# A change to a kernel

A Trainium2 kernel in Tile for eight cores. Each change is traced through the code before it is run; then its result is given, and at the end why.

## The inputs

From the reference program:

~~~python
D_MODEL = 2048
BATCH = 1
SEQ = 512
DEPTH = 1
CHUNK = 64
Q_BLOCK = 128
HEAD_DIM = 128
N_HEADS_DIFF = D_MODEL // 256
DIFF_QK_DIM = HEAD_DIM // 2
N_HEADS_FOX = D_MODEL // 256
WIDTH_DIFF = N_HEADS_DIFF * HEAD_DIM
WIDTH_FOX = N_HEADS_FOX * HEAD_DIM
D_IN_PROJ = 3 * WIDTH_DIFF + 3 * WIDTH_FOX + N_HEADS_FOX
D_FF = 4 * D_MODEL
EPS = 1e-6
OFF_QA = WIDTH_DIFF
OFF_KA = 2 * WIDTH_DIFF
OFF_VA = 3 * WIDTH_DIFF
OFF_QB = 3 * WIDTH_DIFF + WIDTH_FOX
OFF_KB = 3 * WIDTH_DIFF + 2 * WIDTH_FOX
OFF_VB = 3 * WIDTH_DIFF + 3 * WIDTH_FOX
kernel_name = "hybrid_diff_fox_gated_block"
_drawn_inputs = setup_float32
def setup_float32(seed: int = 0) -> dict:
    key = jax.random.key(0)
    ks = jax.random.split(key, 24)
    f32 = jnp.float32
    def dense(k, fan_in, fan_out):
        return jax.random.normal(k, (DEPTH, fan_in, fan_out), f32) * fan_in ** -0.5
    def gain(k, n):
        return 1.0 + 0.05 * jax.random.normal(k, (DEPTH, n), f32)
    def small(k, n, scale=0.01):
        return scale * jax.random.normal(k, (DEPTH, n), f32)
    return {
        "x": jax.random.normal(ks[0], (BATCH, SEQ, D_MODEL), f32),
        "norm_mix": gain(ks[1], D_MODEL),
        "w_in": dense(ks[2], D_MODEL, D_IN_PROJ),
        "b_forget": 2.0 + 0.5 * jax.random.normal(ks[3], (DEPTH, N_HEADS_FOX), f32),
        "qnorm_diff": gain(ks[4], DIFF_QK_DIM),
        "knorm_diff": gain(ks[5], DIFF_QK_DIM),
        "lambda_q1": small(ks[6], DIFF_QK_DIM, 0.1),
        "lambda_k1": small(ks[7], DIFF_QK_DIM, 0.1),
        "lambda_q2": small(ks[8], DIFF_QK_DIM, 0.1),
        "lambda_k2": small(ks[9], DIFF_QK_DIM, 0.1),
        "subln_diff": gain(ks[10], HEAD_DIM),
        "qnorm_fox": gain(ks[11], HEAD_DIM),
        "knorm_fox": gain(ks[12], HEAD_DIM),
        "w_branch_diff": dense(ks[13], WIDTH_DIFF, D_MODEL),
        "w_branch_fox": dense(ks[14], WIDTH_FOX, D_MODEL),
        "w_gate": dense(ks[15], D_MODEL, 2 * D_MODEL),
        "b_gate": small(ks[16], 2 * D_MODEL),
        "w_out": dense(ks[17], D_MODEL, D_MODEL),
        "norm_mlp": gain(ks[18], D_MODEL),
        "w_mlp_up": dense(ks[19], D_MODEL, D_FF),
        "w_mlp_down": dense(ks[20], D_FF, D_MODEL),
    }
def setup_float32(seed=0):
    import zlib
    import numpy as np
    out = dict(_drawn_inputs(seed))
    spreads = {}
    factors = {'qnorm_diff': 3.07,
     'lambda_q1': 132.872,
     'lambda_k2': 166.166,
     'qnorm_fox': 6.37,
     'knorm_fox': 7.322,
     'b_gate': 24.169,
     'lambda_k1': 4.879}
    for name, (base, spread) in spreads.items():
        noise = np.random.default_rng([zlib.crc32(name.encode()), seed]).standard_normal(out[name].shape)
        drawn = base * np.exp(spread * noise) if base else spread * noise
        out[name] = __import__('jax').numpy.asarray(drawn.astype(out[name].dtype))
    for name, factor in factors.items():
        out[name] = (out[name] * factor).astype(out[name].dtype)
    return out
def setup_inputs():
    return {k: jnp.asarray(v).astype(jnp.bfloat16) for k, v in setup_float32(0).items()}
~~~

## The kernel

This version passes the check below.

~~~python
import heapq
from concourse import mybir
import concourse.bass as bass
from concourse.masks import make_identity
ALL = [list(range(8))]
BF = mybir.dt.bfloat16
F32 = mybir.dt.float32
ALU = mybir.AluOpType
AF = mybir.ActivationFunctionType
AX = mybir.AxisListType
EPS = 1e-6
NEG = -1.0e30
SYNC = mybir.DependencyInfo(mybir.DependencyClass.Sync, mybir.DependencyReason.DATA)
def input_shard_spec():
    c = ("core_a", "core_b", "hbm")
    return {
        "x": (None, None, c),
        "norm_mix": (None, c),
        "norm_mlp": (None, c),
        "w_branch_diff": (None, None, c),
        "w_branch_fox": (None, None, c),
        "w_out": (None, None, c),
        "w_mlp_up": (None, None, c),
        "w_mlp_down": (None, c, None),
    }
class Pipe:
    def __init__(self):
        self.now = 0.0
        self.heap = []
        self.n = 0
        self.free = {"A": 0.0, "D": 0.0, "P": 0.0}
    def op(self, e, cost, t):
        self.free[e] = max(self.free[e], t) + cost
        return self.free[e] + 130
    def add(self, gen, ready=None):
        heapq.heappush(self.heap, (self.now if ready is None else ready, self.n, gen))
        self.n += 1
    def step(self, until=None):
        while self.heap and (until is None or self.heap[0][0] <= until):
            ready, _, gen = heapq.heappop(self.heap)
            self.now = max(self.now, ready)
            r = next(gen, None)
            if r is not None:
                self.now += r[0]
                self.add(gen, r[1])
    def mm(self, cost, fn):
        self.step(self.now)
        fn()
        self.now += cost
def kernel(tc, ins, outs):
    nc = tc.nc
    ET = mybir.EngineType
    with (
        tc.manual_schedule(engines={ET.PE, ET.DVE, ET.Activation, ET.Pool, ET.SP}),
        tc.sbuf_pool(name="big", bufs=1) as big,
        tc.sbuf_pool(name="cst", bufs=1) as cst,
        tc.sbuf_pool(name="wk", bufs=1) as wk,
        tc.psum_pool(name="ps", bufs=1) as ps,
    ):
        emit(tc, nc, ins, outs[0], big, cst, wk, ps)
def emit(tc, nc, ins, out, big, cst, wk, ps):
    V, A, P, T, S = nc.vector, nc.scalar, nc.gpsimd, nc.tensor, nc.sync
    def after(inst, earlier):
        tc.add_manual_dep(inst.ins, earlier.ins.name, SYNC, reason="load order")
    w_d = big.tile([128, 16, 385], BF, name="w_d", offset=0)
    w_f = big.tile([128, 16, 384], BF, name="w_f", offset=12320)
    wg = [big.tile([128, 16, 256], BF, name=f"wg{i}", offset=24608 + 8192 * i) for i in range(2)]
    hT = big.tile([128, 8, 2, 512], BF, name="hT", offset=40992)
    orv = [[big.tile([128, 8, 256], BF, name=f"orv{b}{h}", offset=57376 + 4096 * (2 * b + h)) for h in range(2)] for b in range(2)]
    mrv = [[big.tile([128, 8, 256], BF, name=f"mrv{h}{m}", offset=73760 + 4096 * (2 * h + m)) for m in range(2)] for h in range(2)]
    wb = big.tile([128, 16, 256], BF, name="wb", offset=90144)
    wo = big.tile([128, 16, 256], BF, name="wo", offset=98336)
    wu = big.tile([128, 16, 1024], BF, name="wu", offset=106528)
    def psa(nm):
        return ps.tile([128, 512], F32, name=nm, tag="a", bufs=4)
    def pstr(nm):
        return ps.tile([128, 1024], BF, name=nm, tag="tr", bufs=2)
    def pspv(nm):
        return ps.tile([128, 512], F32, name=nm, tag="pv", bufs=2)
    def gather(cc, sem, dst, src, pat="R p f -> S p R f"):
        inc = cc.remote_dma_broadcast_einops(dst, src, remote_sem=sem, repeat=pat)
        cc.wait_inc(sem, inc, acquire=[dst])
    xn = cst.tile([128, 4, 256], BF, name="xn")
    small = cst.tile([128, 2], BF, name="small")
    xsrc = ins["x"][0].rearrange("(t p) c -> p t c", p=128)
    A.dma_start(out=xn[:, 0:2, :], in_=xsrc[:, 0:2, :])
    A.dma_start(out=small[:], in_=ins["norm_mix"][0].rearrange("(k p) -> p k", p=128))
    A.dma_start(out=xn[:, 2:4, :], in_=xsrc[:, 2:4, :])
    pid = nc.sync.partition_id()
    pidv = nc.vector.partition_id()
    wgsrc = ins["w_gate"][0].rearrange("(k p) c -> p k c", p=128)
    def load_gate(b, k0, k1):
        return S.dma_start(out=wg[b][:, k0:k1, :], in_=wgsrc[:, k0:k1, bass.ds(pid * 256 + 2048 * b, 256)])
    load_gate(0, 0, 4)
    load_gate(0, 4, 8)
    wfl = ins["w_in"][0].rearrange("(k p) c -> p k c", p=128)
    ident = cst.tile([128, 128], BF, name="ident")
    make_identity(nc, ident[:])
    ssr = cst.tile([128, 8, 4], F32, name="ssr")
    c1 = tc.collective(
        replica_groups=ALL,
        shared_outs=[ssr[:], hT[:]] + [o[:] for b in orv for o in b] + [m[:] for h in mrv for m in h],
        sems=13,
    )
    cc = c1.__enter__()
    sems = list(cc.sems)
    ones = cst.tile([128, 128], F32, name="ones")
    P.memset(ones[:], 1.0)
    onesb = cst.tile([128, 128], BF, name="onesb")
    P.memset(onesb[:], 1.0)
    expo = cst.tile([128, 4], F32, name="expo")
    P.memset(expo[:], -0.5)
    E = cst.tile([128, 512], F32, name="E")
    P.iota(E[:], pattern=[[1, 512]], base=-384, channel_multiplier=-1, allow_small_or_imprecise_dtypes=True)
    g1 = cst.tile([128, 2], F32, name="g1")
    V.tensor_copy(out=g1[:], in_=small[:])
    warm = psa("warm")
    def warmup(n):
        for _ in range(n):
            T.matmul(warm[:, 0:128], lhsT=ident[:], rhs=ident[:], start=True, stop=True)
    warmup(12)
    xT = cst.tile([128, 2, 512], BF, name="xT")
    hs = [wk.tile([128, 2, 128], BF, name=f"hs{t}") for t in range(4)]
    ss = cst.tile([128, 4], F32, name="ss")
    junk = wk.tile([128, 256], F32, name="junk")
    pth = [ps.tile([128, 1024], BF, name=f"pth{t}", tag="tr" if t < 2 else "pv", bufs=2) for t in range(4)]
    hops = []
    for t in range(4):
        for k in range(2):
            T.transpose(pth[t][:, k * 128 : (k + 1) * 128], xn[:, t, k * 128 : (k + 1) * 128], ident[:])
        hops.append(V.tensor_tensor(out=hs[t][:], in0=pth[t][:, 0:256].rearrange("p (k f) -> p k f", k=2), in1=g1[:].unsqueeze(2).to_broadcast([128, 2, 128]), op=ALU.mult))
        sq_last = A.activation(out=junk[:], in_=xn[:, t, :], func=AF.Square, accum_out=ss[:, t : t + 1])
    wg0_last = load_gate(0, 8, 16)
    after(wg0_last, hops[0])
    for t in range(4):
        gather(cc, sems.pop(0), hT[:, :, :, t * 128 : (t + 1) * 128], hs[t][:], "R p k f -> S p R k f")
        if t == 0:
            gather(cc, sems.pop(0), ssr[:], ss[:])
    for t in range(4):
        V.tensor_copy(out=xT[:, :, t * 128 : (t + 1) * 128], in_=pth[t][:, 0:256].rearrange("p (k f) -> p k f", k=2))
    warmup(16)
    chain = []
    def load(o, i, depth=3):
        d = S.dma_start(out=o, in_=i)
        if len(chain) >= depth:
            after(d, chain[-depth])
        chain.append(d)
        return d
    sm2 = cst.tile([128, 12], BF, name="sm2")
    lamv = cst.tile([128, 4, 64], BF, name="lamv")
    def col(name):
        return ins[name][0].rearrange("(p o) -> p o", o=1)
    bgs = ins["b_gate"][0].rearrange("(b k p) -> p b k", p=128, b=2)
    little = []
    for b in range(2):
        little.append((sm2[:, 8 + 2 * b : 10 + 2 * b], lambda b=b: bgs[:, b, bass.ds(pid * 2, 2)]))
    little.append((sm2[:, 5:6], lambda: ins["b_forget"][:, bass.ds(pid, 1)].broadcast_to([128, 1])))
    for j, nm in ((0, "qnorm_diff"), (1, "knorm_diff")):
        little.append((sm2[0:64, j : j + 1], lambda nm=nm: col(nm)))
        little.append((sm2[64:128, j : j + 1], lambda nm=nm: col(nm)))
    for j, nm in ((2, "qnorm_fox"), (3, "knorm_fox"), (4, "subln_diff")):
        little.append((sm2[:, j : j + 1], lambda nm=nm: col(nm)))
    for j, nm in enumerate(("lambda_q1", "lambda_k1", "lambda_q2", "lambda_k2")):
        little.append((lamv[:, j, :], lambda nm=nm: ins[nm].broadcast_to([128, 64])))
    little.append((sm2[:, 6:8], lambda: ins["norm_mlp"][0].rearrange("(k p) -> p k", p=128)))
    for k0 in (0, 8):
        d = load_gate(1, k0, k0 + 8)
        after(d, wg0_last)
        chain.append(d)
    load(w_d[:, :, 384:385], wfl[:, :, bass.ds(pid + 6144, 1)])
    for k0 in range(0, 16, 4):
        for s in range(3):
            load(w_d[:, k0 : k0 + 4, s * 128 : (s + 1) * 128], wfl[:, k0 : k0 + 4, bass.ds(pid * 128 + 1024 * s, 128)], depth=5)
            if k0 + s < 3:
                o, i = little.pop(0)
                S.dma_start(out=o, in_=i())
    for o, i in little[:7]:
        S.dma_start(out=o, in_=i())
    del little[:7]
    for k0 in (0, 8):
        for s in range(3):
            if little:
                o, i = little.pop(0)
                S.dma_start(out=o, in_=i())
            load(w_f[:, k0 : k0 + 8, s * 128 : (s + 1) * 128], wfl[:, k0 : k0 + 8, bass.ds(pid * 128 + 3072 + 1024 * s, 128)])
    load(wb[:, 0:8, :], ins["w_branch_diff"][0].rearrange("(k p) c -> p k c", p=128))
    load(wb[:, 8:16, :], ins["w_branch_fox"][0].rearrange("(k p) c -> p k c", p=128))
    wosrc = ins["w_out"][0].rearrange("(k p) c -> p k c", p=128)
    for k0 in (0, 8):
        load(wo[:, k0 : k0 + 8, :], wosrc[:, k0 : k0 + 8, :])
    wusrc = ins["w_mlp_up"][0].rearrange("(k p) c -> p k c", p=128)
    def load_up(k0):
        return load(wu[:, k0 : k0 + 2, :], wusrc[:, k0 : k0 + 2, :], depth=2)
    for k0 in range(0, 16, 2):
        load_up(k0)
    M = cst.tile([128, 128], BF, name="M")
    P.memset(M[:], 0.0)
    P.affine_select(out=M[:], in_=M[:], pattern=[[-1, 128]], compare_op=ALU.is_ge, fill=NEG, base=0, channel_multiplier=1)
    U = cst.tile([128, 128], F32, name="U")
    P.memset(U[:], -1.0)
    P.affine_select(out=U[:], in_=U[:], pattern=[[1, 128]], compare_op=ALU.is_ge, fill=0.0, base=0, channel_multiplier=-1)
    sl8 = cst.tile([128, 8], F32, name="sl8")
    for h in range(8):
        P.memset(sl8[:, h : h + 1], 2.0 ** -(h + 1))
    nsl = cst.tile([128, 1], F32, name="nsl")
    V.tensor_copy(out=nsl[:], in_=sl8[:, bass.ds(pidv, 1)])
    A.activation(out=E[:], in_=E[:], func=AF.Abs, scale=nsl[:])
    V.tensor_scalar(out=E[:], in0=E[:], scalar1=-1.0, scalar2=None, op0=ALU.mult)
    V.memset(E[0:64, 448:512], NEG)
    vx = cst.tile([128, 4], F32, name="vx")
    V.tensor_reduce(out=vx[:], in_=ssr[:].rearrange("p r t -> p t r"), axis=AX.X, op=ALU.add)
    V.tensor_scalar(out=vx[:], in0=vx[:], scalar1=1.0 / 2048, scalar2=EPS, op0=ALU.mult, op1=ALU.add)
    r1 = cst.tile([128, 4], F32, name="r1")
    P.tensor_tensor(out=r1[:], in0=vx[:], in1=expo[:], op=ALU.pow)
    evx = cst.tile([128, 4], F32, name="evx")
    V.tensor_scalar(out=evx[:], in0=vx[:], scalar1=EPS, scalar2=None, op0=ALU.mult)
    rhb = cst.tile([128, 4], BF, name="rhb")
    V.tensor_copy(out=rhb[:], in_=r1[:])
    rlo = cst.tile([128, 4], F32, name="rlo")
    V.tensor_tensor(out=rlo[:], in0=r1[:], in1=rhb[:], op=ALU.subtract)
    rd = wk.tile([128, 2, 4, 128], BF, name="rd", tag="rd", bufs=1)
    for j, r in enumerate((rhb, rlo)):
        V.tensor_tensor(out=rd[:, j], in0=ident[:].unsqueeze(1).to_broadcast([128, 4, 128]), in1=r[:].unsqueeze(2).to_broadcast([128, 4, 128]), op=ALU.mult)
    R1 = cst.tile([128, 512], F32, name="R1")
    gz = [big.tile([128, 2, 2, 256], F32, name=f"gz{m}", offset=139296 + 4096 * m) for m in range(2)]
    def gate_evac(b, m, pg, h0=0, h1=2):
        pv, rv = (a[:].rearrange("p (h f) -> p h f", h=2)[:, h0:h1] for a in (pg, R1))
        V.tensor_tensor(out=gz[m][:, h0:h1, b, :], in0=pv, in1=rv, op=ALU.mult)
    pg = [psa(f"pgd{m}") for m in range(2)]
    for t in range(4):
        for k0, k1 in ((0, 8), (8, 16)) if t == 0 else ((0, 16),):
            for m in range(2):
                for k in range(k0, k1):
                    T.matmul(pg[m][:, t * 128 : (t + 1) * 128], lhsT=wg[0][:, k, m * 128 : (m + 1) * 128], rhs=hT[:, k // 2, k % 2, t * 128 : (t + 1) * 128], start=(k == 0), stop=(k == 15))
        if t == 2:
            pR = pspv("pR")
            for j in range(2):
                T.matmul(pR[:], lhsT=onesb[:], rhs=rd[:, j].rearrange("p t f -> p (t f)"), start=(j == 0), stop=(j == 1))
            A.copy(out=R1[:], in_=pR[:])
    for m in range(2):
        gate_evac(0, m, pg[m])
    def fox_gate(m, pgf, h0, h1):
        def one(k):
            c0, c1 = 256 * h0, 256 * h1
            T.matmul(pgf[:, c0:c1], lhsT=wg[1][:, k, m * 128 : (m + 1) * 128], rhs=hT[:, k // 2, k % 2, c0:c1], start=(k == 0), stop=(k == 15))
        return [(131 * (h1 - h0), lambda k=k: one(k)) for k in range(16)]
    def run(todo, n):
        for cost, fn in todo[:n]:
            pipe.mm(cost, fn)
        del todo[:n]
    pipe = Pipe()
    pgf = psa("pgf0")
    run(fox_gate(0, pgf, 0, 2), 16)
    gate_evac(1, 0, pgf)
    hb = cst.tile([128, 4], F32, name="hb")
    V.tensor_scalar(out=hb[:], in0=sm2[:, 8:12], scalar1=0.5, scalar2=None, op0=ALU.mult)
    def tanh(b, m):
        g = gz[m][:, :, b, :]
        A.activation(out=g, in_=g, func=AF.Tanh, bias=hb[:, 2 * b + m : 2 * b + m + 1], scale=0.5)
    for b, m in ((0, 0), (0, 1), (1, 0)):
        tanh(b, m)
    sf = cst.tile([128, 12], F32, name="sf")
    gq = cst.tile([128, 2], F32, name="gq")
    gsub = cst.tile([128, 1], F32, name="gsub")
    neglam = cst.tile([128, 1], F32, name="neglam")
    lsum = cst.tile([128, 2], F32, name="lsum")
    lexp = cst.tile([128, 2], F32, name="lexp")
    V.tensor_copy(out=sf[:, 5:6], in_=sm2[:, 5:6])
    def small_vectors():
        V.tensor_copy(out=sf[:, 0:5], in_=sm2[:, 0:5])
        V.tensor_scalar(out=gq[:, 0:1], in0=sf[:, 0:1], scalar1=sf[:, 1:2], scalar2=64.0**-0.5, op0=ALU.mult, op1=ALU.mult)
        V.tensor_scalar(out=gq[:, 1:2], in0=sf[:, 2:3], scalar1=sf[:, 3:4], scalar2=128.0**-0.5, op0=ALU.mult, op1=ALU.mult)
        V.tensor_scalar(out=gsub[:], in0=sf[:, 4:5], scalar1=0.8 * 128.0**0.5, scalar2=None, op0=ALU.mult)
        small_vec.append(1)
        yield 0, pipe.op("D", 500, pipe.now) + 1500
        ljunk = wk.tile([128, 64], F32, name="ljunk")
        for j in range(2):
            V.tensor_tensor_reduce(out=ljunk[:], in0=lamv[:, 2 * j, :], in1=lamv[:, 2 * j + 1, :], scale=1.0, scalar=0.0, op0=ALU.mult, op1=ALU.add, accum_out=lsum[:, j : j + 1])
        A.activation(out=lexp[:], in_=lsum[:], func=AF.Exp)
        V.tensor_scalar(out=neglam[:], in0=lexp[:, 1:2], scalar1=lexp[:, 0:1], scalar2=-0.2, op0=ALU.subtract, op1=ALU.add)
        V.tensor_copy(out=sf[:, 6:8], in_=sm2[:, 6:8])
        small_done.append(1)
        yield 0, pipe.op("D", 700, pipe.now)
    small_done, small_vec = [], []
    kT = [cst.tile([128, 512], BF, name=f"kT{b}") for b in range(2)]
    vv = [[cst.tile([128, 128], BF, name=f"v{b}{t}") for t in range(4)] for b in range(2)]
    os_ = [[cst.tile([128, 256], BF, name=f"os{b}{h}") for h in range(2)] for b in range(2)]
    cb = cst.tile([128, 512], F32, name="cb")
    osem = {(b, h): sems.pop(0) for b in range(2) for h in range(2)}
    def softmax(lg, bias, n, p, s):
        nl = wk.tile([128, 512], F32, name="nl", bufs=3)
        nm = wk.tile([128, 1], F32, name="nm", bufs=4)
        V.tensor_tensor_reduce(out=nl[:, 0:n], in0=lg, in1=bias, scale=-1.0, scalar=3.0e38, op0=ALU.add, op1=ALU.min, accum_out=nm[:])
        A.activation(out=p, in_=nl[:, 0:n], func=AF.Exp, bias=nm[:], scale=-1.0, accum_out=s)
    y = cst.tile([128, 4], F32, name="y")
    cb_done = []
    o_left = {(b, h): 2 for b in range(2) for h in range(2)}
    pv = [1] * 2
    def forget():
        ya = wk.tile([128, 4], F32, name="ya")
        ydum = wk.tile([128, 4], F32, name="ydum")
        A.activation(out=ya[:], in_=y[:], func=AF.Abs)
        A.activation(out=ya[:], in_=ya[:], func=AF.Exp, scale=-1.0)
        A.activation(out=ya[:], in_=ya[:], func=AF.Ln, bias=1.0)
        A.activation(out=ydum[:], in_=y[:], func=AF.Tanh)
        lf = wk.tile([128, 4], F32, name="lf")
        V.scalar_tensor_tensor(out=lf[:], in0=y[:], scalar=0.0, in1=ya[:], op0=ALU.min, op1=ALU.subtract)
        nx = wk.tile([128, 4], F32, name="nx")
        V.memset(nx[:, 0:1], 0.0)
        for t in range(1, 4):
            V.tensor_tensor(out=nx[:, t : t + 1], in0=nx[:, t - 1 : t], in1=lf[:, t - 1 : t], op=ALU.subtract)
        ul = wk.tile([128, 512], F32, name="ul", tag="rd", bufs=1)
        for t in range(4):
            P.tensor_scalar(out=ul[:, t * 128 : (t + 1) * 128], in0=U[:], scalar1=lf[:, t : t + 1], scalar2=nx[:, t : t + 1], op0=ALU.mult, op1=ALU.add)
        x = pipe.op("A", 1600, pipe.op("A", 200, pipe.now))
        x = pipe.op("P", 1600, pipe.op("D", 700, x))
        pipe.free["A"] += 1280
        yield 0, x + 80
        while not pv:
            yield 0, pipe.now + 200
        pc = pspv("pcum")
        T.matmul(pc[:], lhsT=ones[:], rhs=ul[:], start=True, stop=True)
        A.copy(out=cb[:], in_=pc[:])
        pipe.op("A", 480, pipe.now + 1200)
        cb_done.append(1)
        yield 1050, pipe.now
    def attention(b, t, pq):
        n = (t + 1) * 128
        ns, w = (4, 64) if b == 0 else (2, 128)
        sq = wk.tile([128, 4 * 65], F32, name="sq", bufs=4)
        sqv = sq[:, 0 : ns * (w + 1)].rearrange("p (s w) -> p s w", s=ns)
        P.tensor_copy(out=sqv[:, :, w], in_=evx[:, t : t + 1].to_broadcast([128, ns]))
        yield 0, 0
        A.activation(out=sqv[:, :, 0:w], in_=pq[:, 0:256].rearrange("p (s w) -> p s w", s=ns), func=AF.Square, scale=float(w) ** -0.5)
        A.activation(out=vv[b][t][:], in_=pq[:, 256:384], func=AF.Copy, scale=r1[:, t : t + 1])
        if b == 0:
            A.activation(out=y[:, t : t + 1], in_=pq[:, 384:385], func=AF.Identity, scale=r1[:, t : t + 1], bias=sf[:, 5:6])
        s4 = wk.tile([128, 4], F32, name="s4", bufs=6)
        V.tensor_reduce(out=s4[:, 0:ns], in_=sqv, axis=AX.X, op=ALU.add)
        rs = wk.tile([128, 4], F32, name="rs", bufs=6)
        P.tensor_tensor(out=rs[:, 0:ns], in0=s4[:, 0:ns], in1=expo[:, 0:ns], op=ALU.pow)
        x = pipe.op("A", 260, pipe.now + 190)
        pipe.op("A", 250, x)
        if b == 0:
            pipe.op("A", 100, pipe.now + 190)
        x = pipe.op("D", 340, x)
        yield 0, pipe.op("P", 350 + 160 * ns, x)
        qk = wk.tile([128, 256], BF, name="qk", bufs=3)
        V.tensor_tensor(out=qk[:].rearrange("p (s w) -> p s w", s=ns), in0=pq[:, 0:256].rearrange("p (s w) -> p s w", s=ns), in1=rs[:, 0:ns].unsqueeze(2).to_broadcast([128, ns, w]), op=ALU.mult)
        yield 0, pipe.op("D", 340, pipe.now) + 80
        while not small_vec:
            yield 0, pipe.now + 200
        pt = pstr(f"ptq{b}{t}")
        for j in range(2):
            T.transpose(pt[:, j * 128 : (j + 1) * 128], qk[:, j * 128 : (j + 1) * 128], ident[:])
        qT = wk.tile([128, 128], BF, name="qT", bufs=3)
        V.tensor_scalar(out=qT[:], in0=pt[:, 0:128], scalar1=gq[:, b : b + 1], scalar2=None, op0=ALU.mult)
        A.copy(out=kT[b][:, t * 128 : (t + 1) * 128], in_=pt[:, 128:256])
        x = pipe.now + 330
        yield 130, max(pipe.op("D", 190, x), pipe.op("A", 160, x)) + 80
        while b == 1 and not cb_done:
            yield 0, pipe.now + 300
        s = wk.tile([128, 2], F32, name="s", bufs=6)
        rc = wk.tile([128, 2], F32, name="rc", bufs=6)
        if b == 0:
            p = wk.tile([128, 2, 512], BF, name="p", bufs=3)
            l0 = psa(f"lg{t}")
            l1 = ps.tile([128, 512], F32, name=f"lh{t}", tag="tr", bufs=2) if t > 1 else psa(f"lh{t}")
            lgs = [l0[:, 0:n], l1[:, 0:n]]
            for i, lg in enumerate(lgs):
                T.matmul(lg, lhsT=qT[64 * i : 64 * i + 64, :], rhs=kT[0][64 * i : 64 * i + 64, 0:n], start=True, stop=True)
            for i, lg in enumerate(lgs):
                softmax(lg, E[:, 384 - 128 * t : 512], n, p[:, i, 0:n], s[:, i : i + 1])
            x = pipe.now
            for i in range(2):
                x = max(x, pipe.now + (i + 1) * n / 1.95) + 190
                x = pipe.op("D", 90 + 1.04 * n, x)
                x2 = pipe.op("A", 280 + 0.83 * n, x)
                x = pipe.now
            yield 2 * n / 1.95, x2
            while not small_done:
                yield 0, pipe.now + 200
            V.reciprocal(out=rc[:, 1:2], in_=s[:, 1:2])
            c = wk.tile([128, 1], F32, name="c", bufs=6)
            V.tensor_scalar(out=c[:], in0=rc[:, 1:2], scalar1=s[:, 0:1], scalar2=neglam[:], op0=ALU.mult, op1=ALU.mult)
            es = wk.tile([128, 1], F32, name="es", bufs=6)
            P.tensor_scalar(out=es[:], in0=s[:, 0:1], scalar1=s[:, 0:1], scalar2=128 * EPS, op0=ALU.mult, op1=ALU.mult)
            pc = wk.tile([128, 512], BF, name="pc", bufs=3)
            V.scalar_tensor_tensor(out=pc[:, 0:n], in0=p[:, 1, 0:n], scalar=c[:], in1=p[:, 0, 0:n], op0=ALU.mult, op1=ALU.add)
            yield 0, pipe.op("D", 530 + 1.04 * n, pipe.now) + 80
        else:
            pc = wk.tile([128, 512], BF, name="pf", bufs=2)
            lg = psa(f"lf{t}")
            T.matmul(lg[:, 0:n], lhsT=qT[:], rhs=kT[1][:, 0:n], start=True, stop=False)
            T.matmul(lg[:, n - 128 : n], lhsT=ident[:], rhs=M[:], start=False, stop=True)
            softmax(lg[:, 0:n], cb[:, 0:n], n, pc[:, 0:n], s[:, 0:1])
            x = pipe.op("A", 280 + 0.83 * n, pipe.op("D", 90 + 1.04 * n, pipe.now + n / 1.95 + 260))
            yield n / 1.95 + 66, x + 80
            V.reciprocal(out=rc[:, 0:1], in_=s[:, 0:1])
            pipe.op("D", 80, pipe.now)
        pt = pstr(f"ptp{b}{t}")
        for j in range(t + 1):
            T.transpose(pt[:, j * 128 : (j + 1) * 128], pc[:, j * 128 : (j + 1) * 128], ident[:])
        pT = wk.tile([128, 512], BF, name="pT", bufs=3)
        V.tensor_copy(out=pT[:, 0:n], in_=pt[:, 0:n])
        x = pipe.now + n / 1.95 + 190
        yield n / 1.95, pipe.op("D", 70 + 0.55 * n, x) + 80
        while not pv:
            yield 0, pipe.now + 200
        pv.pop()
        po = pspv(f"po{b}{t}")
        for j in range(t + 1):
            T.matmul(po[:, 0:128], lhsT=pT[:, j * 128 : (j + 1) * 128], rhs=vv[b][j][:], start=(j == 0), stop=(j == t))
        on = wk.tile([128, 128], BF, name="on", bufs=3)
        if b == 0:
            o2 = wk.tile([128, 128], F32, name="o2", bufs=2)
            so = wk.tile([128, 1], F32, name="so", bufs=6)
            A.activation(out=o2[:], in_=po[:, 0:128], func=AF.Square, accum_out=so[:])
            ro = wk.tile([128, 1], F32, name="ro", bufs=6)
            P.tensor_tensor(out=so[:], in0=so[:], in1=es[:], op=ALU.add)
            P.tensor_tensor(out=ro[:], in0=so[:], in1=expo[:, 0:1], op=ALU.pow)
            yield n / 1.95, pipe.op("P", 800, pipe.op("A", 340, pipe.now + n / 1.95 + 190))
            A.activation(out=on[:], in_=po[:, 0:128], func=AF.Copy, scale=ro[:])
            yield 0, pipe.op("A", 200, pipe.now) + 80
        else:
            A.activation(out=on[:], in_=po[:, 0:128], func=AF.Copy, scale=rc[:, 0:1])
            yield n / 1.95, pipe.op("A", 200, pipe.now + n / 1.95 + 190) + 80
        pv.append(1)
        pt = pstr(f"pto{b}{t}")
        T.transpose(pt[:, 0:128], on[:], ident[:])
        dst = os_[b][t // 2][:, (t % 2) * 128 : (t % 2) * 128 + 128]
        if b == 0:
            o_inst = A.activation(out=dst, in_=pt[:, 0:128], func=AF.Copy, scale=gsub[:])
        else:
            o_inst = V.tensor_copy(out=dst, in_=pt[:, 0:128])
        x = pipe.op("D" if b else "A", 190, pipe.now + 260)
        o_left[b, t // 2] -= 1
        if o_left[b, t // 2] == 0:
            pipe.op("P", 50, x)
            gather(cc, osem[b, t // 2], orv[b][t // 2][:], os_[b][t // 2][:])
        yield 66, pipe.now
    pgf = psa("pgf1")
    todo = fox_gate(1, pgf, 0, 1)
    for pair in range(2):
        pq = [psa(f"pqd{2 * pair + i}") for i in range(2)]
        gens = [attention(0, 2 * pair + i, pq[i]) for i in range(2)]
        for g in gens:
            next(g)
        for k in range(16):
            for i in range(2):
                t = 2 * pair + i
                pipe.mm(198, lambda: T.matmul(pq[i][:, 0:385], lhsT=hT[:, k // 2, k % 2, t * 128 : (t + 1) * 128], rhs=w_d[:, k, :], start=(k == 0), stop=(k == 15)))
            if k % 4 == 3 and k < 15:
                run(todo, 6)
        if pair == 0:
            gate_evac(1, 1, pgf, 0, 1)
            pipe.op("D", 350, pipe.now)
            pipe.add(small_vectors(), pipe.now + 1000)
        for i in range(2):
            pipe.add(gens[i])
        if pair == 1:
            pipe.add(forget(), pipe.now + 600)
    for t in range(4):
        pq = psa(f"pqf{t}")
        gen = attention(1, t, pq)
        next(gen)
        for k in range(16):
            pipe.mm(197, lambda: T.matmul(pq[:, 0:384], lhsT=hT[:, k // 2, k % 2, t * 128 : (t + 1) * 128], rhs=w_f[:, k, :], start=(k == 0), stop=(k == 15)))
        pipe.add(gen)
    pgf = psa("pgf1b")
    run(fox_gate(1, pgf, 1, 2), 16)
    gate_evac(1, 1, pgf, 1, 2)
    pipe.op("D", 350, pipe.now + 190)
    tanh(1, 1)
    pipe.op("A", 610, pipe.now + 900)
    ms = [[wk.tile([128, 256], BF, name=f"ms{h}{m}") for m in range(2)] for h in range(2)]
    pb = {}
    def branch(h, m, b):
        if b == 0:
            pb[h, m] = psa(f"pb{h}{m}")
        for k in range(8):
            pipe.mm(131, lambda: T.matmul(pb[h, m][:, b * 256 : (b + 1) * 256], lhsT=wb[:, 8 * b + k, m * 128 : (m + 1) * 128], rhs=orv[b][h][:, k, :], start=(k == 0), stop=(k == 7)))
    for h in range(2):
        for m in range(2):
            branch(h, m, 0)
    pipe.step()
    for h in range(2):
        for m in range(2):
            branch(h, m, 1)
            gm = big.tile([128, 512], F32, name=f"gm{h}{m}", offset=32800 + 2048 * m)
            V.scalar_tensor_tensor(out=gm[:], in0=gz[m][:, h, :, :].rearrange("p b f -> p (b f)"), scalar=1.0, in1=pb[h, m][:], op0=ALU.add, op1=ALU.mult)
            V.tensor_tensor(out=ms[h][m][:], in0=gm[:, 0:256], in1=gm[:, 256:512], op=ALU.add)
            gather(cc, sems.pop(0), mrv[h][m][:], ms[h][m][:])
    c1.__exit__(None, None, None)
    xrv = [[big.tile([128, 8, 256], BF, name=f"xrv{h}{m}", offset=40992 + 4096 * (2 * h + m)) for m in range(2)] for h in range(2)]
    ssr2 = cst.tile([128, 8, 4], F32, name="ssr2")
    c2 = tc.collective(replica_groups=ALL, shared_outs=[x[:] for h in xrv for x in h] + [ssr2[:]], sems=5)
    cc = c2.__enter__()
    sems = list(cc.sems)
    x2T = cst.tile([128, 2, 512], BF, name="x2T")
    sq2 = big.tile([128, 2, 512], BF, name="sq2", offset=94240)
    xs = [[wk.tile([128, 256], BF, name=f"xs{h}{m}") for m in range(2)] for h in range(2)]
    for h in range(2):
        pw = [psa(f"pw{h}{m}") for m in range(2)]
        for mk in range(2):
            for m in range(2):
                for k in range(8):
                    T.matmul(pw[m][:, 0:256], lhsT=wo[:, 2 * k + mk, m * 128 : (m + 1) * 128], rhs=mrv[h][mk][:, k, :], start=(mk == 0 and k == 0), stop=(mk == 1 and k == 7))
        for m in range(2):
            po = pw[m]
            x2 = x2T[:, m, h * 256 : (h + 1) * 256]
            V.scalar_tensor_tensor(out=x2, in0=po[:, 0:256], scalar=0.5, in1=xT[:, m, h * 256 : (h + 1) * 256], op0=ALU.mult, op1=ALU.add)
            V.tensor_scalar(out=xs[h][m][:], in0=x2, scalar1=sf[:, 6 + m : 7 + m], scalar2=None, op0=ALU.mult)
            gather(cc, sems.pop(0), xrv[h][m][:], xs[h][m][:])
            A.activation(out=sq2[:, m, h * 256 : (h + 1) * 256], in_=x2, func=AF.Square)
    u = big.tile([128, 8, 512], BF, name="u", offset=32800)
    wdn = [big.tile([128, 2048], BF, name=f"wdn{k}", offset=4096 * k if k < 6 else 24608 + 4096 * (k - 6)) for k in range(8)]
    wdsrc = ins["w_mlp_down"][0].rearrange("(k p) c -> p k c", p=128)
    ss2 = cst.tile([128, 4], F32, name="ss2")
    xsel = [big.tile([128, 2, 2048], BF, name="xsel0", offset=139296), big.tile([128, 2, 2048], BF, name="xsel1", offset=98336)]
    for x in xsel:
        P.memset(x[:], 0.0)
    v2 = cst.tile([128, 4], F32, name="v2")
    r2 = cst.tile([128, 4], F32, name="r2")
    for h in range(2):
        for mp in range(4):
            pu = psa(f"pu{h}{mp}")
            for j in range(2):
                m = 2 * mp + j
                for mk in range(2):
                    for k in range(8):
                        mm = T.matmul(pu[:, j * 256 : (j + 1) * 256], lhsT=wu[:, 2 * k + mk, m * 128 : (m + 1) * 128], rhs=xrv[h][mk][:, k, :], start=(mk == 0 and k == 0), stop=(mk == 1 and k == 7))
            rl = big.tile([128, 2, 256], F32, name=f"rl{h}{mp}", offset=90144 + 2048 * (mp % 2))
            A.activation(out=rl[:], in_=pu[:].rearrange("p (j f) -> p j f", j=2), func=AF.Relu)
            V.tensor_tensor(out=u[:, 2 * mp : 2 * mp + 2, h * 256 : (h + 1) * 256], in0=rl[:], in1=rl[:], op=ALU.mult)
            if h == 0 and mp == 1:
                for k in range(8):
                    d = load(wdn[k][:], wdsrc[:, k, :])
                    if k == 0:
                        after(d, mm)
                pss = pspv("pss")
                for t in range(4):
                    for m in range(2):
                        T.matmul(pss[:, t : t + 1], lhsT=sq2[:, m, t * 128 : (t + 1) * 128], rhs=onesb[:, 0:1], start=(m == 0), stop=(m == 1))
                V.tensor_copy(out=ss2[:], in_=pss[:, 0:4])
                gather(cc, sems.pop(0), ssr2[:], ss2[:])
                c2.__exit__(None, None, None)
            if h == 1 and mp == 1:
                V.tensor_reduce(out=v2[:], in_=ssr2[:].rearrange("p r t -> p t r"), axis=AX.X, op=ALU.add)
                V.tensor_scalar(out=v2[:], in0=v2[:], scalar1=1.0 / 2048, scalar2=EPS, op0=ALU.mult, op1=ALU.add)
                V.reciprocal(out=r2[:], in_=v2[:])
            if h == 1 and mp in (1, 2):
                for t in (2 * mp - 2, 2 * mp - 1):
                    pt = pstr(f"ptn{t}")
                    for m in range(2):
                        T.transpose(pt[:, m * 128 : (m + 1) * 128], x2T[:, m, t * 128 : (t + 1) * 128], ident[:])
                    V.tensor_scalar(out=xsel[t // 2][:, t % 2, bass.ds(pidv * 256, 256)], in0=pt[:, 0:256], scalar1=v2[:, t : t + 1], scalar2=None, op0=ALU.mult)
    pieces = [(t, q, q + 2) for t in range(3) for q in (0, 2)] + [(3, 0, 2), (3, 2, 3), (3, 3, 3.5), (3, 3.5, 4)]
    np_ = len(pieces)
    arv, frv = [], []
    for i, (t, q0, q1) in enumerate(pieces):
        w = int(64 * (q1 - q0))
        off = 4096 * t + int(1024 * q0)
        arv.append(big.tile([128, 8, w], BF, name=f"arv{i}", offset=57376 + off))
        frv.append(big.tile([128, 8, w], BF, name=f"frv{i}", offset=73760 + off))
    with tc.collective(replica_groups=ALL, shared_outs=[a[:] for a in arv] + [f[:] for f in frv], sems=2 * np_) as cc:
        sems = list(cc.sems)
        evac = {}
        def finish(i):
            t, q0, q1 = pieces[i]
            w = int(64 * (q1 - q0))
            fs = wk.tile([128, w], BF, name=f"fs{i}")
            if t < 3:
                pr = wk.tile([128, 128], F32, name="acc", bufs=2)
                V.tensor_reduce(out=pr[:], in_=arv[i][:].rearrange("p r f -> p f r"), axis=AX.X, op=ALU.add)
            else:
                pr = pspv(f"pr{i}")
                for r in range(8):
                    T.matmul(pr[:, 0:w], lhsT=ident[:], rhs=arv[i][:, r, :], start=(r == 0), stop=(r == 7))
            V.tensor_scalar(out=fs[:], in0=pr[:, 0:w], scalar1=r2[:, t : t + 1], scalar2=None, op0=ALU.mult)
            gather(cc, sems.pop(0), frv[i][:], fs[:])
            if i < np_ - 4:
                store(i)
        def store(i):
            t, q0, q1 = pieces[i]
            return (A if i == np_ - 2 else S).dma_start(out=out[0, t * 128 : (t + 1) * 128, int(512 * q0) : int(512 * q1)].rearrange("p (r f) -> p r f", r=8), in_=frv[i][:])
        def send(i):
            t, q0, q1 = pieces[i]
            w = int(64 * (q1 - q0))
            part = big.tile([128, 8, w], BF, name=f"part{i}", offset=90144 + 4096 * (t % 2) + int(1024 * q0))
            flat = part[:].rearrange("p r f -> p (r f)")
            q = q0
            while q < q1:
                n = int(512 * min(1, q1 - q))
                c = int(512 * q)
                pd = psa(f"pd{t}{q}")
                for k in range(8):
                    T.matmul(pd[:, 0:n], lhsT=u[:, k, t * 128 : (t + 1) * 128], rhs=wdn[k][:, c : c + n], start=(k == 0), stop=(k == 7))
                o = c - int(512 * q0)
                evac[i] = V.tensor_tensor(out=flat[:, o : o + n], in0=pd[:, 0:n], in1=xsel[t // 2][:, t % 2, c : c + n], op=ALU.add)
                q += 1
            sem = sems.pop(0)
            inc = cc.remote_dma_broadcast_einops(arv[i][:], part[:], remote_sem=sem, rearrange="R p S f -> S p R f")
            cc.wait_inc(sem, inc, acquire=[arv[i][:]])
        for i in range(np_):
            send(i)
            if 0 < i < np_ - 2:
                finish(i - 1)
        for i in range(np_ - 3, np_):
            finish(i)
            if i == np_ - 3:
                after(store(i - 1), evac[np_ - 1])
            store(i)
~~~

## The check

Each version is built for the chip and then run in the instruction-level simulator with its race detector on. The run must end, and the outputs must be finite and agree with the reference within bounds. A version can fail by a data race, a semaphore race, a deadlock, NaN or inf, wrong values, a read of memory that it has not written, or a refusal by the build. The simulator fills memory that was never written with NaN and refuses most reads of bytes that still belong to an earlier tile. Tile gives a tile its slot at its first write; tiles of one tag take their slots in the order in which the code first writes them, while other ready work may be reordered; a deadlock over slots is found when the kernel is built.

## Change 1, to the kernel above

~~~diff
--- before.py
+++ after.py
@@ -21,7 +21,7 @@
         "w_branch_fox": (None, None, c),
         "w_out": (None, None, c),
         "w_mlp_up": (None, None, c),
-        "w_mlp_down": (None, c, None),
+        "w_mlp_down": (None, None, c),
     }
 class Pipe:
     def __init__(self):
@@ -355,9 +355,9 @@
             T.transpose(pt[:, j * 128 : (j + 1) * 128], qk[:, j * 128 : (j + 1) * 128], ident[:])
         qT = wk.tile([128, 128], BF, name="qT", bufs=3)
         V.tensor_scalar(out=qT[:], in0=pt[:, 0:128], scalar1=gq[:, b : b + 1], scalar2=None, op0=ALU.mult)
-        A.copy(out=kT[b][:, t * 128 : (t + 1) * 128], in_=pt[:, 128:256])
+        V.tensor_copy(out=kT[b][:, t * 128 : (t + 1) * 128], in_=pt[:, 128:256])
         x = pipe.now + 330
-        yield 130, max(pipe.op("D", 190, x), pipe.op("A", 160, x)) + 80
+        yield 130, pipe.op("D", 190, pipe.op("D", 190, x) - 130) + 80
         while b == 1 and not cb_done:
             yield 0, pipe.now + 300
         s = wk.tile([128, 2], F32, name="s", bufs=6)
@@ -481,6 +481,8 @@
         for k in range(8):
             pipe.mm(131, lambda: T.matmul(pb[h, m][:, b * 256 : (b + 1) * 256], lhsT=wb[:, 8 * b + k, m * 128 : (m + 1) * 128], rhs=orv[b][h][:, k, :], start=(k == 0), stop=(k == 7)))
     for h in range(2):
+        while o_left[0, h]:
+            pipe.step(pipe.heap[0][0])
         for m in range(2):
             branch(h, m, 0)
     pipe.step()
@@ -493,12 +495,13 @@
             gather(cc, sems.pop(0), mrv[h][m][:], ms[h][m][:])
     c1.__exit__(None, None, None)
     xrv = [[big.tile([128, 8, 256], BF, name=f"xrv{h}{m}", offset=40992 + 4096 * (2 * h + m)) for m in range(2)] for h in range(2)]
+    ua = [[big.tile([128, 8, 2, 256], BF, name=f"ua0{i}", offset=o) for i, o in enumerate((57376, 65568, 139296, 90144))]]
     ssr2 = cst.tile([128, 8, 4], F32, name="ssr2")
-    c2 = tc.collective(replica_groups=ALL, shared_outs=[x[:] for h in xrv for x in h] + [ssr2[:]], sems=5)
+    c2 = tc.collective(replica_groups=ALL, shared_outs=[x[:] for h in xrv for x in h] + [ssr2[:]] + [a[:] for a in ua[0]], sems=9)
     cc = c2.__enter__()
     sems = list(cc.sems)
     x2T = cst.tile([128, 2, 512], BF, name="x2T")
-    sq2 = big.tile([128, 2, 512], BF, name="sq2", offset=94240)
+    sq2 = wk.tile([128, 2, 512], BF, name="sq2", tag="rd", bufs=1)
     xs = [[wk.tile([128, 256], BF, name=f"xs{h}{m}") for m in range(2)] for h in range(2)]
     for h in range(2):
         pw = [psa(f"pw{h}{m}") for m in range(2)]
@@ -507,20 +510,19 @@
                 for k in range(8):
                     T.matmul(pw[m][:, 0:256], lhsT=wo[:, 2 * k + mk, m * 128 : (m + 1) * 128], rhs=mrv[h][mk][:, k, :], start=(mk == 0 and k == 0), stop=(mk == 1 and k == 7))
         for m in range(2):
-            po = pw[m]
             x2 = x2T[:, m, h * 256 : (h + 1) * 256]
-            V.scalar_tensor_tensor(out=x2, in0=po[:, 0:256], scalar=0.5, in1=xT[:, m, h * 256 : (h + 1) * 256], op0=ALU.mult, op1=ALU.add)
-            V.tensor_scalar(out=xs[h][m][:], in0=x2, scalar1=sf[:, 6 + m : 7 + m], scalar2=None, op0=ALU.mult)
+            V.scalar_tensor_tensor(out=x2, in0=pw[m][:, 0:256], scalar=0.5, in1=xT[:, m, h * 256 : (h + 1) * 256], op0=ALU.mult, op1=ALU.add)
+            last_x = V.tensor_scalar(out=xs[h][m][:], in0=x2, scalar1=sf[:, 6 + m : 7 + m], scalar2=None, op0=ALU.mult)
             gather(cc, sems.pop(0), xrv[h][m][:], xs[h][m][:])
             A.activation(out=sq2[:, m, h * 256 : (h + 1) * 256], in_=x2, func=AF.Square)
-    u = big.tile([128, 8, 512], BF, name="u", offset=32800)
-    wdn = [big.tile([128, 2048], BF, name=f"wdn{k}", offset=4096 * k if k < 6 else 24608 + 4096 * (k - 6)) for k in range(8)]
+    wdn = big.tile([128, 64, 256], BF, name="wdn", offset=0)
     wdsrc = ins["w_mlp_down"][0].rearrange("(k p) c -> p k c", p=128)
+    for k in range(0, 64, 8):
+        d = load(wdn[:, k : k + 8, :], wdsrc[:, k : k + 8, :], depth=2)
+        if k == 0:
+            after(d, last_x)
+    us = [[big.tile([128, 2, 256], BF, name=f"us{h}{i}", offset=32800 + 1024 * (4 * h + i)) for i in range(4)] for h in range(2)]
     ss2 = cst.tile([128, 4], F32, name="ss2")
-    xsel = [big.tile([128, 2, 2048], BF, name="xsel0", offset=139296), big.tile([128, 2, 2048], BF, name="xsel1", offset=98336)]
-    for x in xsel:
-        P.memset(x[:], 0.0)
-    v2 = cst.tile([128, 4], F32, name="v2")
     r2 = cst.tile([128, 4], F32, name="r2")
     for h in range(2):
         for mp in range(4):
@@ -529,85 +531,49 @@
                 m = 2 * mp + j
                 for mk in range(2):
                     for k in range(8):
-                        mm = T.matmul(pu[:, j * 256 : (j + 1) * 256], lhsT=wu[:, 2 * k + mk, m * 128 : (m + 1) * 128], rhs=xrv[h][mk][:, k, :], start=(mk == 0 and k == 0), stop=(mk == 1 and k == 7))
-            rl = big.tile([128, 2, 256], F32, name=f"rl{h}{mp}", offset=90144 + 2048 * (mp % 2))
+                        T.matmul(pu[:, j * 256 : (j + 1) * 256], lhsT=wu[:, 2 * k + mk, m * 128 : (m + 1) * 128], rhs=xrv[h][mk][:, k, :], start=(mk == 0 and k == 0), stop=(mk == 1 and k == 7))
+            rl = wk.tile([128, 2, 256], F32, name=f"rl{h}{mp}", tag="p", bufs=3)
             A.activation(out=rl[:], in_=pu[:].rearrange("p (j f) -> p j f", j=2), func=AF.Relu)
-            V.tensor_tensor(out=u[:, 2 * mp : 2 * mp + 2, h * 256 : (h + 1) * 256], in0=rl[:], in1=rl[:], op=ALU.mult)
-            if h == 0 and mp == 1:
-                for k in range(8):
-                    d = load(wdn[k][:], wdsrc[:, k, :])
-                    if k == 0:
-                        after(d, mm)
+            V.tensor_tensor(out=us[h][mp][:], in0=rl[:], in1=rl[:], op=ALU.mult)
+            gather(cc, sems.pop(0), ua[h][mp][:], us[h][mp][:], "R p j f -> S p R j f")
+            if h == 0 and mp == 0:
                 pss = pspv("pss")
                 for t in range(4):
                     for m in range(2):
                         T.matmul(pss[:, t : t + 1], lhsT=sq2[:, m, t * 128 : (t + 1) * 128], rhs=onesb[:, 0:1], start=(m == 0), stop=(m == 1))
                 V.tensor_copy(out=ss2[:], in_=pss[:, 0:4])
                 gather(cc, sems.pop(0), ssr2[:], ss2[:])
+            if h == 0 and mp == 3:
                 c2.__exit__(None, None, None)
-            if h == 1 and mp == 1:
-                V.tensor_reduce(out=v2[:], in_=ssr2[:].rearrange("p r t -> p t r"), axis=AX.X, op=ALU.add)
-                V.tensor_scalar(out=v2[:], in0=v2[:], scalar1=1.0 / 2048, scalar2=EPS, op0=ALU.mult, op1=ALU.add)
-                V.reciprocal(out=r2[:], in_=v2[:])
+                ua.append([big.tile([128, 8, 2, 256], BF, name=f"ua1{i}", offset=o) for i, o in enumerate((73760, 81952, 98336, 40992))])
+                c3 = tc.collective(replica_groups=ALL, shared_outs=[a[:] for a in ua[1]], sems=4)
+                cc = c3.__enter__()
+                sems = list(cc.sems)
+                x2n = wk.tile([128, 4, 256], BF, name="x2n", tag="rd", bufs=1)
+            if h == 1 and mp == 0:
+                V.tensor_reduce(out=r2[:], in_=ssr2[:].rearrange("p r t -> p t r"), axis=AX.X, op=ALU.add)
+                V.tensor_scalar(out=r2[:], in0=r2[:], scalar1=1.0 / 2048, scalar2=EPS, op0=ALU.mult, op1=ALU.add)
+                V.reciprocal(out=r2[:], in_=r2[:])
             if h == 1 and mp in (1, 2):
                 for t in (2 * mp - 2, 2 * mp - 1):
                     pt = pstr(f"ptn{t}")
                     for m in range(2):
                         T.transpose(pt[:, m * 128 : (m + 1) * 128], x2T[:, m, t * 128 : (t + 1) * 128], ident[:])
-                    V.tensor_scalar(out=xsel[t // 2][:, t % 2, bass.ds(pidv * 256, 256)], in0=pt[:, 0:256], scalar1=v2[:, t : t + 1], scalar2=None, op0=ALU.mult)
-    pieces = [(t, q, q + 2) for t in range(3) for q in (0, 2)] + [(3, 0, 2), (3, 2, 3), (3, 3, 3.5), (3, 3.5, 4)]
-    np_ = len(pieces)
-    arv, frv = [], []
-    for i, (t, q0, q1) in enumerate(pieces):
-        w = int(64 * (q1 - q0))
-        off = 4096 * t + int(1024 * q0)
-        arv.append(big.tile([128, 8, w], BF, name=f"arv{i}", offset=57376 + off))
-        frv.append(big.tile([128, 8, w], BF, name=f"frv{i}", offset=73760 + off))
-    with tc.collective(replica_groups=ALL, shared_outs=[a[:] for a in arv] + [f[:] for f in frv], sems=2 * np_) as cc:
-        sems = list(cc.sems)
-        evac = {}
-        def finish(i):
-            t, q0, q1 = pieces[i]
-            w = int(64 * (q1 - q0))
+                    V.tensor_copy(out=x2n[:, t, :], in_=pt[:, 0:256])
+    c3.__exit__(None, None, None)
+    pieces = [(0, 0, 256), (1, 0, 256), (2, 0, 256), (3, 0, 128), (3, 128, 192), (3, 192, 256)]
+    frv = [big.tile([128, 8, b - a], BF, name=f"frv{i}", offset=106528 + 4096 * t + 16 * a) for i, (t, a, b) in enumerate(pieces)]
+    with tc.collective(replica_groups=ALL, shared_outs=[f[:] for f in frv], sems=len(pieces)) as cc:
+        for i, (t, a, b) in enumerate(pieces):
+            w, c0 = b - a, (t % 2) * 128
+            pd = psa(f"pd{i}")
+            n = 0
+            for mp in range(4):
+                for r in range(8):
+                    for j in range(2):
+                        T.matmul(pd[:, 0:w], lhsT=ua[t // 2][mp][:, r, j, c0 : c0 + 128], rhs=wdn[:, r * 8 + 2 * mp + j, a:b], start=(n == 0), stop=(n == 63))
+                        n += 1
             fs = wk.tile([128, w], BF, name=f"fs{i}")
-            if t < 3:
-                pr = wk.tile([128, 128], F32, name="acc", bufs=2)
-                V.tensor_reduce(out=pr[:], in_=arv[i][:].rearrange("p r f -> p f r"), axis=AX.X, op=ALU.add)
-            else:
-                pr = pspv(f"pr{i}")
-                for r in range(8):
-                    T.matmul(pr[:, 0:w], lhsT=ident[:], rhs=arv[i][:, r, :], start=(r == 0), stop=(r == 7))
-            V.tensor_scalar(out=fs[:], in0=pr[:, 0:w], scalar1=r2[:, t : t + 1], scalar2=None, op0=ALU.mult)
-            gather(cc, sems.pop(0), frv[i][:], fs[:])
-            if i < np_ - 4:
-                store(i)
-        def store(i):
-            t, q0, q1 = pieces[i]
-            return (A if i == np_ - 2 else S).dma_start(out=out[0, t * 128 : (t + 1) * 128, int(512 * q0) : int(512 * q1)].rearrange("p (r f) -> p r f", r=8), in_=frv[i][:])
-        def send(i):
-            t, q0, q1 = pieces[i]
-            w = int(64 * (q1 - q0))
-            part = big.tile([128, 8, w], BF, name=f"part{i}", offset=90144 + 4096 * (t % 2) + int(1024 * q0))
-            flat = part[:].rearrange("p r f -> p (r f)")
-            q = q0
-            while q < q1:
-                n = int(512 * min(1, q1 - q))
-                c = int(512 * q)
-                pd = psa(f"pd{t}{q}")
-                for k in range(8):
-                    T.matmul(pd[:, 0:n], lhsT=u[:, k, t * 128 : (t + 1) * 128], rhs=wdn[k][:, c : c + n], start=(k == 0), stop=(k == 7))
-                o = c - int(512 * q0)
-                evac[i] = V.tensor_tensor(out=flat[:, o : o + n], in0=pd[:, 0:n], in1=xsel[t // 2][:, t % 2, c : c + n], op=ALU.add)
-                q += 1
-            sem = sems.pop(0)
-            inc = cc.remote_dma_broadcast_einops(arv[i][:], part[:], remote_sem=sem, rearrange="R p S f -> S p R f")
-            cc.wait_inc(sem, inc, acquire=[arv[i][:]])
-        for i in range(np_):
-            send(i)
-            if 0 < i < np_ - 2:
-                finish(i - 1)
-        for i in range(np_ - 3, np_):
-            finish(i)
-            if i == np_ - 3:
-                after(store(i - 1), evac[np_ - 1])
-            store(i)
+            V.scalar_tensor_tensor(out=fs[:], in0=pd[:, 0:w], scalar=r2[:, t : t + 1], in1=x2n[:, t, a:b], op0=ALU.mult, op1=ALU.add)
+            gather(cc, cc.sems[i], frv[i][:], fs[:])
+            S.dma_start(out=out[0, t * 128 : (t + 1) * 128, :].rearrange("p (r f) -> p r f", r=8)[:, :, a:b], in_=frv[i][:])
~~~

### Trace

1. The hunks, in order.
- `input_shard_spec`: `w_mlp_down` goes from row shards to column shards.
- `attention`: the `kT` copy moves from ScalarE to VectorE, and the modelled time of that stage changes.
- Branch loop: `while o_left[0, h]: pipe.step(pipe.heap[0][0])` is added before the b=0 branches.
- Collective 2: `ua0` (four tiles) is added, and sems go from 5 to 9.
- `sq2` moves to wk tag "rd"; `po` is dropped; `last_x` is named.
- `wdn` becomes one `[128, 64, 256]` tile at offset 0. `us` replaces `u`. `xsel`, its memsets and `v2` go.
- MLP up: `rl` moves to tag "p", `us` is gathered into `ua`, the sum of squares moves to mp 0, and `c2` exits at (0,3).
- A new `c3` with `ua1`, and `x2n` in tag "rd".
- MLP down: 64-deep accumulation per piece, one gather per piece into `frv`, then a store. The reduce-scatter code goes.

2. Shard shape. The spec `(None, None, c)` gives 8192 rows by 2048/8 = 256 columns per core. `rearrange("(k p) c -> p k c", p=128)` yields k = 64, matching `wdn` `[128, 64, 256]`. The loads at k = 0, 8, ..., 56 cover all 64 rows of tiles.

3. `kT` copy. `V.tensor_copy(out=kT..., in_=pt[:, 128:256])` reads bf16 PSUM and writes bf16 SBUF. The PSUM page allows VectorE reads of any dtype, and there is one PSUM input. The logits matmul reads `kT` written under the same name. Legal.

4. Does the changed timing break emission order? The stage now ends at now+330+190+190+130+80 = now+920 on a free DVE, against now+730 before, so logits are emitted about 190 ns later. PSUM tag "a" has four slots, and the danger is `lf3` being emitted after all four `pb` tiles, whose last reads are emitted only after `pipe.step()`, and so after `lf3`. Let T be the end of the `pqf3` matmuls. The first stage ends near T+1850, `qk` near T+2400, the transpose stage near T+3320. `pgf1b` runs T..T+2096, `pb00` to 3144, `pb01` to 4192, `pb10` to 5240; `pb11` is first written only then. So `lf3` comes about 1900 ns before the fourth `pb`, before contention. Its readers (`softmax`) are emitted in the same stage, so `pb11` can take a freed slot. Costs yielded by other generators advance `now` for both sides, and the new `while` can only emit generator work earlier relative to `pb`. Earlier allocations: with `pqd0..pqd3` held, `lg0` and `lh0` follow the emission of both `qk` reads, and a later `lg` only helps there.

5. Can the new `while` spin or pop an empty heap? A generator decrements `o_left` before its last yield, so while `o_left[0, h]` is nonzero its generator is in the heap. Waiting generators yield `pipe.now + 200` or `pipe.now + 300`, beyond `until`, so each call ends and time advances. `small_vectors` and holders of `pv` are in the heap too. It closes, and it guarantees that the gather into `orv[0][h]` is emitted before `branch(h, m, 0)` reads it.

6. Addresses of `ua0`. Each tile is 8·2·256·2 = 8192 bytes.
- 57376..65568 and 65568..73760: the old `orv`.
- 139296..147488: the old `gz` pair (2 × 4096).
- 90144..98336: the old `wb`.

`orv` and `wb` are last read by `branch(h, m, 1)`, `gz` by the `gm` operation, all before `c1.__exit__`. `sq2` at 94240 and `rl` at 90144 would have collided with the last one; both have moved. No live tile overlaps.

7. Addresses of `ua1`: 73760 and 81952 are `mrv`, 98336 is `wo`, 40992..49184 is `xrv[0][0]` and `xrv[0][1]`. `mrv` and `wo` are last read by the `pw` matmuls. `xrv[0]` is read by the h=0 `pu` matmuls, mp 0..3, all emitted before the `ua.append`. `xrv[1]` sits at 49184..57376, outside `ua1`, and is still needed for h=1. The peers may write only once `c3` has collected readiness; the tiles are in its `shared_outs`, so the release of those readers is what it depends on. The inner protocol of the collective is not printed.

8. `wdn`, `us`, `frv`. `wdn` takes 0..32768, inside `w_d`, `w_f` and `wg0` (end 32800). `us` takes 32800..40992, eight tiles of 1024 bytes; `gm` (32800..36896) and `wg1` are finished. `frv` lies at 106528 + 4096t + 16a with 16·w bytes: t=3 gives 2048, 1024 and 1024 bytes, contiguous, ending at 122912 inside `wu`, whose last read is the h=1 `pu`. The end of "big" remains 147488.

Loads: the first waits for `last_x`; the second waits for `chain[-2]`, a `wu` load. Issue order alone would not prove readers finished, but the tile's placement over the released w tiles does, and those projection readers precede the output projection through data. `last_x` needs no `wdn` byte, so no cycle.

9. Tag reuse. "rd" holds 2048 bytes: `rd` 2·4·128·2, `ul` 512·4, `sq2` 2·512·2, `x2n` 4·256·2. `sq2` follows the `pcum` matmul that reads `ul`. `x2n` is first written at h=1, mp=1; `sq2` is last read by the `pss` matmuls at h=0, mp=0. "p" holds 2·512·2 = 2048 bytes and `rl` 2·256·4 = 2048, three slots, each `rl` read by the next VectorE multiply. `fs` sums to 3·512+256+128+128 = 2048 bytes, as the old pieces did, and `acc` is gone. No growth.

10. Semaphores. `c2`: four `xs`, four `us[0]`, one `ssr2` = 9; the pops are four before the loop, two at mp 0, one each at mp 1..3. `c3`: four for `us[1]`. Last collective: six pieces, six. Each is one broadcast and one wait. `ua0` is read after two later collectives have opened, but each `wait_inc(..., acquire=[dst])` stands before its exit. How exits recycle semaphores is not printed, and the printed lines show no shared count.

11. Removed waits. `v2` and `xsel` have no readers left. `after(store(i - 1), evac[...])` goes with its store. `ssr2` is gathered at h=0, mp=0 and read at h=1, mp=0, in time for `r2`.

12. Indices and arithmetic. Core r holds up-columns r·1024 + m·128 + p, so row tile r·8 + m with m = 2·mp + j: exactly `wdn[:, r * 8 + 2 * mp + j, a:b]`. First trip: mp=r=j=0, n=0, start; middle: mp=2, r=0, j=0, n=32, tile 4; last: mp=3, r=7, j=1, tile 63, n=63, stop. Each tile is used once. Tokens: t=3 uses `ua[1]`, c0=128, token 256+128 = 384. The result `pd * r2 + x2n` equals the old `(pd + x2·v2)·r2`, since r2 = 1/v2. `x2n` columns t are written at mp=1 (0,1) and mp=2 (2,3). `scalar_tensor_tensor` has one PSUM tensor, an fp32 `[128,1]` scalar and one SBUF tensor, legal.

13. PSUM. `pd` is at most 256 fp32 columns, 1024 bytes in one bank; only piece 0's first matmul of a group starts it, and each piece has its own tile. The `pss` columns share a bank, but each pair completes before the next start clears the bits, so finished data stays, as the Trainium skill's PSUM page states: bits are cleared, not data.

14. Stores. `out` viewed as p, r=8, f=256, sliced a:b, matches `frv` `[128, 8, b-a]`. The pieces tile 0..256 for every t, so all 2048 columns are written, with no overlap between stores.

15. Weighing. No fault stands. The riskiest access is the remote write of `ua1[3]` onto `xrv[0]`; it closes on `c3` being opened after h=0, mp=3, with that tile in `shared_outs`. The residual risks are slot order from the altered timing model and the hidden semaphore handling over four collectives. The forecast is a pass.

Verdict before the run: it passes the check (chance of passing: 85 in 100).

### Result

The version passed the check.

## Why change 1 passed

A near version read memory that it had not written, or went out of bounds:

~~~text
concourse.bass_interp.WorkerFailure: Worker process crashed during simulation: 1 (exit code 1), 2 (exit code 1), 3 (exit code 1), 4 (exit code 1), 5 (exit code 1), 7 (exit code 1), 8 (exit code 1)
Worker 1 raised RuntimeError: Attempt to read data for sbuf tensor orv01_114 (id: 12) accessed memory that's uninitialized
(The other workers' errors are in this exception's `raised`, and on stderr.)
~~~

From that version to this one:

~~~diff
--- before.py
+++ after.py
@@ -482,4 +482,6 @@
             pipe.mm(131, lambda: T.matmul(pb[h, m][:, b * 256 : (b + 1) * 256], lhsT=wb[:, 8 * b + k, m * 128 : (m + 1) * 128], rhs=orv[b][h][:, k, :], start=(k == 0), stop=(k == 7)))
     for h in range(2):
+        while o_left[0, h]:
+            pipe.step(pipe.heap[0][0])
         for m in range(2):
             branch(h, m, 0)
~~~

The place most likely to break is the first read of `orv[0][h]`. Those bytes arrive only through `gather(cc, osem[b, t // 2], orv[b][t // 2][:], os_[b][t // 2][:])`, which an attention generator emits when `o_left` for that pair reaches 0. `branch(h, m, 0)` emits matmuls with `rhs=orv[b][h][:, k, :]`. The semaphore count that `wait_inc` announces holds later accesses of the acquired buffer, not those emitted before it, so a matmul emitted before the gather does not wait for it.

The emission order depends on the `Pipe` clock, and this change lengthens a modelled stage: the `kT` copy moves to VectorE and both copies are charged to "D". The near version differs only by lacking `while o_left[0, h]:` with `pipe.step(pipe.heap[0][0])`. Its message names `orv01_114` as uninitialized on read: `orv[0][1]`, b=0, h=1. The message names no instruction, but the only code that reads `orv[0][1]` is the b=0 branch matmul of h=1.

The added loop steps the generators until the count is 0, so the gather stands before the reads on any modelled timing. In the passing kernel before the change, only the modelled times gave that order; the b=1 reads are covered by `pipe.step()`, which drains the heap. The rule comes from the settled semantics of `wait_inc` and from the code.

On a chip. No chip run of this version is shown, and a pass in the simulator leaves that open.

The trace in hindsight. The forecast was right. Step 5 decided it: the loop "guarantees that the gather into `orv[0][h]` is emitted before `branch(h, m, 0)` reads it". The near version's message confirms that need.

Step 13 is false where it says "only piece 0's first matmul of a group starts it": `n = 0` stands inside the loop over the pieces, so `start=(n == 0)` is true once in every piece, and all six pieces start their own group.

Steps 7 and 10 rest on the collective's unprinted inner protocol; the pass settles them for this run in the simulator. Step 8's ordering of the `wdn` loads rests on Tile's tile release. Step 4's times are estimates on an uncontended clock. Step 15 ranked `ua1[3]` over `xrv[0]` as riskiest; the near version broke at the `orv` read instead.

To carry over. When a change alters the modelled costs that decide the emission order of generators, check that each gather into a shared buffer is emitted before the first read of it, by a completion test and not by the clock alone.
